# A change to a kernel

A Trainium2 kernel in Tile. Each change is traced through the code before it is run; then its result is given, and at the end why.

## The inputs

From the reference program:

~~~python
D_MODEL = 1024
BATCH = 1
SEQ = 1024
DEPTH = 2
CHUNK = 64
RMS_EPS = 1e-6
M_HEADS = 4
M_HEAD_DIM = D_MODEL // 4
M_WIDTH = M_HEADS * M_HEAD_DIM
CONV_K = 4
P_GROUPS = 4
P_WINDOWS = (2, 4, 8, 16)
P_GROUP_DIM = D_MODEL // 4
P_WIDTH = P_GROUPS * P_GROUP_DIM
A_IN = 3 * M_WIDTH + 2 * M_HEADS + 2 * P_WIDTH
A_OUT_IN = M_WIDTH + P_WIDTH
C_HEADS = 8
QK_NOPE = 128
QK_ROPE = 64
QK_HEAD = QK_NOPE + QK_ROPE
V_HEAD = 128
Q_LORA = 384
KV_LORA = 256
C_WIDTH = C_HEADS * V_HEAD
C_IN = Q_LORA + KV_LORA + QK_ROPE + C_WIDTH
ROPE_THETA = 10000.0
Q_BLOCK = 128
N_A = (DEPTH + 1) // 2
N_C = DEPTH // 2
kernel_name = 'hybrid_mlstm_pool_mla_stream'
_drawn_inputs = setup_inputs
def setup_inputs(seed: int = 0) -> dict:
    key = jax.random.key(seed)
    ks = list(jax.random.split(key, 32))
    f32 = jnp.float32
    def normal(shape, scale):
        return jax.random.normal(ks.pop(), shape, f32) * scale
    def gain(shape):
        return 1.0 + normal(shape, 0.02)
    x = normal((BATCH, SEQ, D_MODEL), 1.0)
    offsets = jax.random.randint(ks.pop(), (BATCH, 1), 0, 64) * CHUNK
    positions = (offsets + jnp.arange(SEQ)[None, :]).astype(jnp.int32)
    a_b_if = jnp.concatenate([normal((N_A, M_HEADS), 0.1),
                              jnp.linspace(3.0, 6.0, M_HEADS)[None, :] + normal((N_A, M_HEADS), 0.1)], axis=-1)
    return {
        'x': x,
        'positions': positions,
        'a_norm_g': gain((N_A, D_MODEL)),
        'a_w_in': normal((N_A, D_MODEL, A_IN), D_MODEL ** -0.5),
        'a_b_if': a_b_if,
        'a_conv_w': normal((N_A, CONV_K, M_WIDTH), CONV_K ** -0.5),
        'a_conv_b': normal((N_A, M_WIDTH), 0.02),
        'a_w_q': normal((N_A, M_HEADS, M_HEAD_DIM, M_HEAD_DIM), M_HEAD_DIM ** -0.5),
        'a_w_k': normal((N_A, M_HEADS, M_HEAD_DIM, M_HEAD_DIM), M_HEAD_DIM ** -0.5),
        'a_w_v': normal((N_A, M_HEADS, M_HEAD_DIM, M_HEAD_DIM), M_HEAD_DIM ** -0.5),
        'a_head_norm_g': gain((N_A, M_WIDTH)),
        'a_skip': gain((N_A, M_WIDTH)),
        'a_pool_w': normal((N_A, P_GROUPS, P_GROUP_DIM, P_GROUP_DIM), P_GROUP_DIM ** -0.5),
        'a_pool_scale': 1.0 + normal((N_A, P_WIDTH), 0.1),
        'a_w_out': normal((N_A, A_OUT_IN, D_MODEL), A_OUT_IN ** -0.5),
        'c_norm_g': gain((N_C, D_MODEL)),
        'c_w_in': normal((N_C, D_MODEL, C_IN), D_MODEL ** -0.5),
        'c_q_norm_g': gain((N_C, Q_LORA)),
        'c_kv_norm_g': gain((N_C, KV_LORA)),
        'c_w_uq': normal((N_C, Q_LORA, C_HEADS * QK_HEAD), Q_LORA ** -0.5),
        'c_w_ukv': normal((N_C, KV_LORA, C_HEADS * (QK_NOPE + V_HEAD)), KV_LORA ** -0.5),
        'c_qn_g': gain((N_C, QK_HEAD)),
        'c_kn_g': gain((N_C, QK_HEAD)),
        'c_w_out': normal((N_C, C_WIDTH, D_MODEL), C_WIDTH ** -0.5),
    }
def setup_inputs(seed=0):
    import zlib
    import numpy as np
    out = dict(_drawn_inputs(seed))
    spreads = {}
    factors = {'a_norm_g': 3.109,
     'a_conv_b': 4.9,
     'a_head_norm_g': 8.0,
     'a_skip': 8.0,
     'c_norm_g': 8.0,
     'c_q_norm_g': 8.0,
     'c_kv_norm_g': 8.0,
     'c_qn_g': 8.0,
     'c_kn_g': 8.0}
    for name, (base, spread) in spreads.items():
        noise = np.random.default_rng([zlib.crc32(name.encode()), seed]).standard_normal(out[name].shape)
        drawn = base * np.exp(spread * noise) if base else spread * noise
        out[name] = __import__('jax').numpy.asarray(drawn.astype(out[name].dtype))
    for name, factor in factors.items():
        out[name] = (out[name] * factor).astype(out[name].dtype)
    return out
~~~

## The kernel

This version passes the check below. Parts that the changes do not touch are left out, as marked.

~~~python
import numpy as np
from contextlib import ExitStack
import concourse.bacc as bacc
import concourse.bass as bass
import concourse.tile as tile
from concourse import mybir
from concourse.bass_utils import run_bass_kernel_spmd
from concourse.masks import make_identity
F32 = mybir.dt.float32
F32R = mybir.dt.float32r
I32 = mybir.dt.int32
AF = mybir.ActivationFunctionType
ALU = mybir.AluOpType
PSUM = bass.MemoryType.PSUM
DRAM = bass.MemoryType.DRAM
AX = mybir.AxisListType
P = 128
S = 1024
D = 1024
NT = S // P
KD = D // P
HALF = 512
EPS = 1e-6
M_HEADS = 4
HD = 256
WINDOWS = (2, 4, 8, 16)
C_HEADS = 8
NOPE = 128
ROPE = 64
QKH = NOPE + ROPE
# ... lines 31 to 34 left out
A_XM, A_OM, A_GATE, A_ZM, A_XP, A_ZP = 0, 1024, 2048, 2056, 3080, 4104
# ... lines 36 to 42 left out
PAD = 15
TRI = (0, 512, 896, 1152, 1280)
# ... lines 45 to 52 left out
    for _ in range(n):
# ... lines 54 to 64 left out
def hybrid(tc, ins, consts, out, dbg=None):
# ... lines 66 to 69 left out
def _hybrid(ctx, tc, nc, ins, consts, out, dbg):
    V, A, G, T, SY = nc.vector, nc.scalar, nc.gpsimd, nc.tensor, nc.sync
    x_in = ins["x"][0]
    out_d = out[0]
    def pool(name, bufs=1, **kw):
        return tc.tile_pool(name=name, bufs=bufs, reuse_waits="tile", **kw)
    cp = ctx.enter_context(tc.tile_pool(name="const", bufs=1))
    dp = ctx.enter_context(tc.tile_pool(name="dram", bufs=1, space=DRAM))
    pmm = ctx.enter_context(tc.tile_pool(name="pmm", bufs=5, space=PSUM))
    ptr = ctx.enter_context(tc.tile_pool(name="ptr", bufs=3, space=PSUM))
    y_d = dp.tile([2 * D, S], F32, name="y_d")
    x1_d = dp.tile([S, D], F32, name="x1_d")
    rr_d = dp.tile([M_HEADS, 2, TRI[4]], F32, name="rr_d")
    z_d = dp.tile([D, S], F32, name="z_d")
    oz_d = dp.tile([D, S], F32, name="oz_d")
# ... lines 85 to 91 left out
    at = 0
    pieces = []
    def add_rows(name, ap, n):
        nonlocal at
        pieces.append((at, n, ap))
        col[name] = at
        at += n
    add_rows("conv_w", ins["a_conv_w"][0].rearrange("c (k p) -> (c k) p", p=P), 32)
    add_rows("conv_b", ins["a_conv_b"].rearrange("o (k p) -> (o k) p", p=P), 8)
    add_rows("head_g", ins["a_head_norm_g"].rearrange("o (k p) -> (o k) p", p=P), 8)
    add_rows("skip", ins["a_skip"].rearrange("o (k p) -> (o k) p", p=P), 8)
    add_rows("pool_s", ins["a_pool_scale"].rearrange("o (k p) -> (o k) p", p=P), 8)
    add_rows("c_norm_g", ins["c_norm_g"].rearrange("o (k p) -> (o k) p", p=P), 8)
    add_rows("q_norm_g", ins["c_q_norm_g"].rearrange("o (k p) -> (o k) p", p=P), QL_T)
    add_rows("kv_norm_g", ins["c_kv_norm_g"].rearrange("o (k p) -> (o k) p", p=P), KVL_T)
    add_rows("qn_g", ins["c_qn_g"][:, 0:NOPE], 1)
    add_rows("kn_g", ins["c_kn_g"][:, 0:NOPE], 1)
    cols = cp.tile([P, P], F32, name="cols")
    def load_columns():
        G.memset(rows[:], 0.0)
        for r0, n, ap in pieces:
            SY.dma_start(rows[r0:r0 + n, :], ap)
        cols_ps = ptr.tile([P, 512], F32, name="cols_ps", tag="tr")
        T.transpose(cols_ps[:, 0:P], rows[:], ident[:])
# ... lines 116 to 119 left out
    def split(hi, lo, src, hi_eng="pool"):
        if hi_eng == "pool":
            i = G.tensor_scalar(hi, src, 1.0, 1.0, ALU.mult, ALU.mult)
        elif hi_eng == "act":
            i = A.copy(hi, src)
# ... lines 125 to 127 left out
    def split_scaled(hi, lo, src, scale):
        A.activation(hi, src, AF.Copy if isinstance(scale, float) else AF.Identity, scale=scale)
        V.scalar_tensor_tensor(lo, src, scale, hi.bitcast(F32), ALU.mult, ALU.subtract)
    def split_psum(hi, lo, src):
        A.copy(hi, src)
        V.tensor_tensor(lo, src, hi.bitcast(F32), ALU.subtract)
    def mm3(acc, terms, start=True, stop=True):
        n = len(terms)
        for i, ((lh, ll), (rh, rl)) in enumerate(terms):
            T.matmul(acc, lh, rh, start=start and i == 0, stop=False)
            T.matmul(acc, lh, rl, start=False, stop=False)
            T.matmul(acc, ll, rh, start=False, stop=stop and i == n - 1)
    wpool = {}
    def wload(shape, src, hi_eng="pool", own=None, into=None):
        n = int(np.prod(shape[1:]))
        queue = wpool.get("queue", SY)
        wp, WN, nst, nsp = wpool["now"] if own is None else own
        sp_, nst = wpool.get("stage", (wp, nst)) if own is None else (wp, nst)
        st = sp_.tile([P, WN], F32, name="w_st", tag="w_st", bufs=nst)
# ... lines 147 to 151 left out
        hi = wp.tile([P, WN], F32R, name="w_hi", tag="w_hi", bufs=nsp)
# ... lines 153 to 161 left out
        if wpool.pop("behind", None):
# ... lines 163 to 165 left out
    def rstd_of(dst, ssq, n):
        V.tensor_scalar(dst, ssq, 1.0 / n, EPS, ALU.mult, ALU.add)
        shape = list(dst.shape)
        G.tensor_tensor(dst, dst, mhalf[:shape[0], 0:1].to_broadcast(shape), ALU.pow)
    mhalf = cp.tile([P, 1], F32, name="mhalf")
    V.memset(mhalf[:], -0.5)
    w_in = ins["a_w_in"][0]
    wctx = ExitStack()
    wpool["now"] = (wctx.enter_context(pool("weights")), 4 * (HD + 8), 2, 3)
    xctx = ExitStack()
    hp = xctx.enter_context(pool("heads"))
    xp_ = xctx.enter_context(pool("xnT"))
    xnh = xp_.tile([P, KD, S], F32R, name="xnh")
    xnl = xp_.tile([P, KD, S], F32R, name="xnl")
    gt = hp.tile([P, NT, 8], F32, name="gt", bufs=1)
    bif = hp.tile([P, 8], F32, name="bif", bufs=1)
    emt = hp.tile([P, NT, 4], F32, name="emt", bufs=1)
    bs = hp.tile([P, NT, 4], F32, name="bs", bufs=1)
    wst = hp.tile([P, 4, 4], F32, name="wst", bufs=1)
    wint = hp.tile([P, 4, 4], F32, name="wint", bufs=1)
    pcorr = hp.tile([P, 4, 16], F32, name="pcorr", bufs=1)
    vones = hp.tile([P, 2], F32, name="vones", bufs=1)
    vzero = hp.tile([P, 2], F32, name="vzero", bufs=1)
    def om_weights(h):
        width = HD + (8 if h == M_HEADS - 1 else 0)
        c0 = A_OM + h * HD
        res = []
        for kk in range(2):
            wh, wl = wload([P, 4, width], w_in[kk * 512:(kk + 1) * 512, c0:c0 + width].rearrange("(k p) n -> p k n", p=P))
            res += [(wh[:, k, :], wl[:, k, :]) for k in range(4)]
        return res
    def om_tile(h, sig, ws, j):
        width = HD + (8 if h == M_HEADS - 1 else 0)
        sl = slice(j * P, (j + 1) * P)
        ps = pmm.tile([P, 512], F32, name="om_ps", tag="mm")
        mm3(ps[:, 0:width], [((xnh[:, k, sl], xnl[:, k, sl]), ws[k]) for k in range(KD)])
        A.activation(sig[:, j, :], ps[:, 0:HD], AF.Sigmoid)
        if width > HD:
            V.tensor_tensor(gt[:, j, :], ps[:, HD:width], bif[:], ALU.add)
    def new_sig():
        sig = hp.tile([P, NT, HD], F32, name="sig", tag="sig", bufs=1)
        return sig
    with pool("xload") as tp:
        gbc = tp.tile([P, D], F32, name="gbc", bufs=1)
        xts = []
        def load_x(j):
            xt = tp.tile([P, D], F32, name="x_t", tag="x_t", bufs=8)
# ... lines 213 to 221 stand in the diff
        SY.dma_start(pcorr[:].rearrange("p g w -> p (g w)"), consts["pool_corr"].to_broadcast([P, 64]))
        V.memset(vones[:, 0:1], 1.0)
        V.memset(vones[:, 1:2], 0.0)
        V.memset(vzero[:], 0.0)
        sig3 = new_sig()
        def x_norm(j):
            xt = xts[j]
            rs = tp.tile([P, 1], F32, name="x_rs", tag="x_rs", bufs=4)
            sq = tp.tile([P, D], F32, name="x_sq", tag="x_sq", bufs=1)
            A.activation(sq[:], xt[:], AF.Square, accum_out=rs[:])
            rstd_of(rs[:], rs[:], D)
            V.scalar_tensor_tensor(xt[:], xt[:], rs[:], gbc[:], ALU.mult, ALU.mult)
        def x_turn(j):
            xt = xts[j]
            js = slice(j * P, (j + 1) * P)
            for k0 in range(0, KD, 4):
                ps = ptr.tile([P, 512], F32, name="nt_ps", tag="tr")
                for k in range(4):
                    T.transpose(ps[:, k * P:(k + 1) * P], xt[:, (k0 + k) * P:(k0 + k + 1) * P], ident[:])
                split_psum(xnh[:, k0:k0 + 4, js], xnl[:, k0:k0 + 4, js], ps[:].rearrange("p (k t) -> p k t", t=P))
        x_norm(0)
        x_norm(1)
        for j in range(NT):
            if j + 2 < NT:
                x_norm(j + 2)
            x_turn(j)
            if j > 0:
                om_tile(M_HEADS - 1, sig3, ws, j - 1)
            if j == 5:
                load_columns()
        om_tile(M_HEADS - 1, sig3, ws, NT - 1)
        wpool["behind"] = True
    def feat_w(c0):
        return wload([P, KD, P], w_in[:, c0:c0 + P].rearrange("(k p) n -> p k n", p=P))
    def feat_pieces(c0, use, w=None):
        wh, wl = w or feat_w(c0)
        for half in range(2):
            sl = slice(half * HALF, (half + 1) * HALF)
            ps = pmm.tile([P, 512], F32, name="fp_ps", tag="mm")
            mm3(ps[:], [((wh[:, k, :], wl[:, k, :]), (xnh[:, k, sl], xnl[:, k, sl])) for k in range(KD)])
            use(half, ps)
            yield
    def run(gen, n=10 ** 6):
        for _ in range(n):
            if next(gen, gen) is gen:
                return
    def y_store(row0, half, src):
        SY.dma_start(y_d[row0:row0 + P, half * HALF:(half + 1) * HALF], src)
    def xm_pieces(h, xm):
        V.memset(xm[:, :, 0:3], 0.0)
        for f in range(2):
            def use(half, ps):
                A.copy(xm[:, f, 3 + half * HALF:3 + (half + 1) * HALF], ps[:])
            yield from feat_pieces(A_XM + h * HD + f * P, use)
    def new_xm():
        xm = hp.tile([P, 2, 3 + S], F32, name="xm", tag="xm", bufs=1)
        return xm
    def conv(h, c, xm):
        t0 = c * HALF
        xc = hp.tile([P, 2, HALF], F32, name="xc", tag="xc", bufs=2)
        for f in range(2):
            ft = 2 * h + f
            acc = xc[:, f, :]
            A.activation(acc, xm[:, f, t0 + 3:t0 + 3 + HALF], AF.Identity,
                         bias=gcol("conv_b", ft), scale=gcol("conv_w", 3 * 8 + ft))
            for tap in range(3):
                V.scalar_tensor_tensor(acc, xm[:, f, t0 + tap:t0 + tap + HALF], gcol("conv_w", tap * 8 + ft),
                                       acc, ALU.mult, ALU.add)
            A.activation(acc, acc, AF.Silu)
        return xc
    def xp_pieces(g, x0s):
        for f in range(2):
            x0 = hp.tile([P, PAD + S], F32, name="px", tag="px", bufs=2)
            G.memset(x0[:, 0:PAD], 0.0)
            x0s.append(x0)
            def use(half, ps):
                A.copy(x0[:, PAD + half * HALF:PAD + (half + 1) * HALF], ps[:])
            yield from feat_pieces(A_XP + g * HD + f * P, use)
    def windows(g, x0s, half):
        w = WINDOWS[g]
        mh = hb.tile([P, 2, HALF], F32R, name="mh", tag="xh", bufs=2)
        ml = hb.tile([P, 2, HALF], F32R, name="ml", tag="xl", bufs=2)
        for f in range(2):
# ... lines 305 to 311 stand in the diff
            if half == 0:
                V.tensor_tensor(mean[:, 0:16], mean[:, 0:16], pcorr[:, g, :], ALU.mult)
            V.scalar_tensor_tensor(mean, mean, 1.0 / w, x0[:, PAD:], ALU.mult, ALU.subtract)
            split(mh[:, f, :], ml[:, f, :], mean)
# ... lines 316 to 322 stand in the diff
    def pool_out(g, f, wg, mixes, zs):
        fs = slice(f * P, (f + 1) * P)
        for half in range(2):
            mh, ml = mixes[half]
            ps = pmm.tile([P, 512], F32, name="pool_ps", tag="mm")
            mm3(ps[:], [((wg[0][:, k, fs], wg[1][:, k, fs]), (mh[:, k, :], ml[:, k, :])) for k in range(2)])
            z = zs[half]
            V.scalar_tensor_tensor(z[:], ps[:], gcol("pool_s", 2 * g + f), z[:], ALU.mult, ALU.mult)
            y_store(D + g * HD + f * P, half, z[:])
# ... lines 332 to 338 stand in the diff
                y_store(h * HD + f * P, c, y)
            yield from feat_pieces(A_ZM + h * HD + f * P, use, ws[f])
    def gate_math(gp):
        flat = "p j h -> p (j h)"
        i_v = gt[:, :, 0:4]
        f_v = gt[:, :, 4:8]
        def small(name, n=NT):
            t = gp.tile([P, n, 4], F32, name=name)
            return t
        a1, a2, a3, lf = small("g_a1"), small("g_a2"), small("g_a3"), small("g_lf")
        V.scalar_tensor_tensor(a1[:], f_v, -1.0, f_v, ALU.mult, ALU.max)
        A.activation(a1[:], a1[:], AF.Exp, scale=-1.0)
        V.tensor_scalar(a2[:], a1[:], 1.0, None, ALU.add)
        A.activation(a3[:], a2[:], AF.Ln)
        V.scalar_tensor_tensor(a1[:], a2[:], -1.0, a1[:], ALU.add, ALU.subtract)
        V.reciprocal(a2[:], a2[:])
        V.tensor_tensor(a1[:], a1[:], a2[:], ALU.mult)
        V.tensor_tensor(a3[:], a3[:], a1[:], ALU.subtract)
        V.scalar_tensor_tensor(lf[:], f_v, 0.0, a3[:], ALU.min, ALU.subtract)
        ones = gp.tile([P, P], F32, name="g_ones")
        tri = gp.tile([P, P], F32, name="g_tri")
        last = gp.tile([P, P], F32, name="g_last")
        G.memset(ones[:], 1.0)
        G.affine_select(tri[:], ones[:], [[1, P]], ALU.is_ge, 0.0, 0, -1)
        G.affine_select(last[:], ones[:], [[0, P]], ALU.is_equal, 0.0, 1 - P, 1)
        ps = ptr.tile([P, 512], F32, name="g_ps", tag="tr")
        T.matmul(ps[:, 0:32], tri[:], lf[:].rearrange(flat), start=True, stop=True)
        T.matmul(ps[:, 32:64], ones[:], lf[:].rearrange(flat), start=True, stop=True)
        floc = small("g_floc")
        tot = small("g_tot")
        V.tensor_copy(floc[:].rearrange(flat), ps[:, 0:32])
        V.tensor_copy(tot[:].rearrange(flat), ps[:, 32:64])
        base = small("g_base", NT + 1)
        V.memset(base[:, 0, :], 0.0)
        for j in range(NT):
            V.tensor_tensor(base[:, j + 1, :], base[:, j, :], tot[:, j, :], ALU.add)
        V.tensor_tensor(bs[:], i_v, floc[:], ALU.subtract)
        icopy = small("g_ic")
        V.tensor_copy(icopy[:], i_v)
        pr = ptr.tile([P, 512], F32, name="g_pr", tag="tr")
        T.transpose(pr[0:32, 0:P], icopy[:].rearrange(flat), ident[:])
        T.transpose(pr[0:32, P:2 * P], lf[:].rearrange(flat), ident[:])
        rowt = gp.tile([32, 2 * P], F32, name="g_row")
        V.tensor_copy(rowt[:], pr[0:32, 0:2 * P])
        mrow = gp.tile([32, P], F32, name="g_mrow")
        V.tensor_tensor_scan(mrow[:], rowt[:, P:2 * P], rowt[:, 0:P], -3.0e38, ALU.add, ALU.max)
        pc = ptr.tile([P, 512], F32, name="g_pc", tag="tr")
        T.transpose(pc[:, 0:32], mrow[:], ident[0:32, 0:32])
        mcol = small("g_mcol")
        V.tensor_copy(mcol[:].rearrange(flat), pc[:, 0:32])
        pe = ptr.tile([P, 512], F32, name="g_pe", tag="tr")
        T.matmul(pe[:, 0:32], last[:], mcol[:].rearrange(flat), start=True, stop=True)
        ends = small("g_ends")
        V.tensor_copy(ends[:].rearrange(flat), pe[:, 0:32])
        carry = small("g_carry", NT + 1)
        V.memset(carry[:, 0, :], 0.0)
        for j in range(NT):
            V.tensor_tensor(carry[:, j + 1, :], carry[:, j, :], tot[:, j, :], ALU.add)
            V.tensor_tensor(carry[:, j + 1, :], carry[:, j + 1, :], ends[:, j, :], ALU.max)
        V.tensor_tensor(a1[:], floc[:], carry[:, 0:NT, :], ALU.add)
        V.tensor_tensor(mcol[:], mcol[:], a1[:], ALU.max)
        A.activation(emt[:], mcol[:], AF.Exp, scale=-1.0)
        r = small("g_r")
        V.tensor_tensor(r[:], floc[:], mcol[:], ALU.subtract)
        rr = gp.tile([P, 4, 2, 10], F32, name="g_rr")
        for i in range(NT):
            c, ii = divmod(i, 4)
            n = 4 - ii
            bi = base[:, i, :].unsqueeze(1).broadcast_to([P, n, 4])
            V.tensor_tensor(a1[:, 0:n, :], base[:, i:i + n, :], bi, ALU.subtract)
            dst = rr[:, :, c, TRI[ii] // P:TRI[ii + 1] // P].rearrange("p h j -> p j h")
            V.tensor_tensor(dst, a1[:, 0:n, :], r[:, i:i + n, :], ALU.add)
        pq = ptr.tile([P, 512], F32, name="g_pq", tag="tr")
        T.transpose(pq[0:80, 0:P], rr[:].rearrange("p h c n -> p (h c n)"), ident[:])
        rrow = gp.tile([80, P], F32, name="g_rrow")
        V.tensor_copy(rrow[:], pq[0:80, 0:P])
        SY.dma_start(rr_d[:].rearrange("h c (n p) -> (h c n) p", p=P), rrow[:])
        for i in range(4):
            V.tensor_tensor(a1[:, i, :], base[:, 4, :], base[:, i, :], ALU.subtract)
            V.tensor_tensor(a2[:, i, :], base[:, 4 + i, :], base[:, 4, :], ALU.subtract)
        V.tensor_tensor(a1[:, 0:4, :], a1[:, 0:4, :], bs[:, 0:4, :], ALU.add)
        mb = carry[:, 4, :].unsqueeze(1).broadcast_to([P, 4, 4])
        V.tensor_tensor(a1[:, 0:4, :], a1[:, 0:4, :], mb, ALU.subtract)
        A.activation(wst[:], a1[:, 0:4, :], AF.Exp)
# ... lines 423 to 432 stand in the diff
            self.rb = hb.tile([P, TRI[4]], F32, name="rb", tag="rb", bufs=1)
            SY.dma_start(self.rb[:], rr_d[h:h + 1, c, :].to_broadcast([P, TRI[4]]))
        def split_x(self, src):
            xh = hb.tile([P, 2, HALF], F32R, name="xh", tag="xh", bufs=2)
            xl = hb.tile([P, 2, HALF], F32R, name="xl", tag="xl", bufs=2)
            for f in range(2):
                split(xh[:, f, :], xl[:, f, :], src[:, f, :])
            return xh, xl
        def v(self, xhl, wv):
            xh, xl = xhl
            vh = hb.tile([P, 4, HD + 2], F32R, name="vh", tag="vh", bufs=1)
            vl = hb.tile([P, 4, HD + 2], F32R, name="vl", tag="vl", bufs=1)
            V.tensor_copy(vh[:, :, HD:HD + 2], vones[:].unsqueeze(1).broadcast_to([P, 4, 2]))
            V.tensor_copy(vl[:, :, HD:HD + 2], vzero[:].unsqueeze(1).broadcast_to([P, 4, 2]))
            for jj in range(2):
                ps = pmm.tile([P, 512], F32, name="v_ps", tag="mm")
                for j2 in range(2):
                    js = slice((2 * jj + j2) * P, (2 * jj + j2 + 1) * P)
# ... lines 451 to 455 left out
        def kq(self, chl, wk, wq):
            ch, cl = chl
            self.qh = qh = hb.tile([P, 2, HALF], F32R, name="qh", tag="qh", bufs=1)
            self.ql = ql = hb.tile([P, 2, HALF], F32R, name="ql", tag="ql", bufs=1)
            self.kh = kh = hb.tile([P, 2, HALF], F32R, name="kh", tag="kh", bufs=1)
            self.kl = kl = hb.tile([P, 2, HALF], F32R, name="kl", tag="kl", bufs=1)
            if self.c == 0:
                self.kf = kf = hb.tile([P, 2, HALF], F32, name="kf", tag="hs", bufs=1)
            for f in range(2):
                fs = slice(f * P, (f + 1) * P)
                ps = pmm.tile([P, 512], F32, name="k_ps", tag="mm")
                mm3(ps[:], [((wk[0][:, k, fs], wk[1][:, k, fs]), (ch[:, k, :], cl[:, k, :])) for k in range(2)])
                if self.c == 0:
                    A.activation(kf[:, f, :], ps[:], AF.Copy, scale=HD ** -0.5)
# ... lines 470 to 472 left out
                ps = pmm.tile([P, 512], F32, name="q_ps", tag="mm")
                mm3(ps[:], [((wq[0][:, k, fs], wq[1][:, k, fs]), (ch[:, k, :], cl[:, k, :])) for k in range(2)])
                split_psum(qh[:, f, :], ql[:, f, :], ps[:])
        def decay(self):
            h, c, rb = self.h, self.c, self.rb
            for i in range(4):
                tr = slice(TRI[i], TRI[i + 1])
                A.activation(rb[:, tr], rb[:, tr], AF.Exp, bias=bs[:, 4 * c + i, h:h + 1])
                dg = rb[:, TRI[i]:TRI[i] + P]
                G.affine_select(dg, dg, [[1, P]], ALU.is_ge, 0.0, 0, -1)
        def scores(self):
            rb, kh, kl, qh, ql = self.rb, self.kh, self.kl, self.qh, self.ql
            self.sh = sh = hb.tile([P, TRI[4]], F32R, name="sh", tag="sh", bufs=1)
            self.sl = sl_ = hb.tile([P, TRI[4]], F32R, name="sl", tag="sl", bufs=1)
            for i in range(4):
                n = HALF - i * P
                ks = slice(i * P, (i + 1) * P)
                tr = slice(TRI[i], TRI[i + 1])
                ps = pmm.tile([P, 512], F32, name="s_ps", tag="mm")
                mm3(ps[:, 0:n], [((kh[:, k, ks], kl[:, k, ks]), (qh[:, k, i * P:], ql[:, k, i * P:])) for k in range(2)])
                V.tensor_tensor(rb[:, tr], ps[:, 0:n], rb[:, tr], ALU.mult)
                split(sh[:, tr], sl_[:, tr], rb[:, tr])
        def update(self):
            h, kf, vh, vl = self.h, self.kf, self.vh, self.vl
            sth = hb.tile([P, 2, HD + 2], F32R, name="sth", tag="sth", bufs=1)
            stl = hb.tile([P, 2, HD + 2], F32R, name="stl", tag="stl", bufs=1)
            kwh = hb.tile([P, 4, HD], F32R, name="kwh", tag="kh", bufs=1)
            kwl = hb.tile([P, 4, HD], F32R, name="kwl", tag="kl", bufs=1)
            for i in range(4):
                pt = ptr.tile([P, 512], F32, name="kT_ps", tag="tr")
                for f in range(2):
                    T.transpose(pt[:, f * P:(f + 1) * P], kf[:, f, i * P:(i + 1) * P], ident[:])
                split_scaled(kwh[:, i, :], kwl[:, i, :], pt[:, 0:HD], wst[:, i, h:h + 1])
            yield
            acc0 = pmm.tile([P, 512], F32, name="st0", tag="mm")
            acc1 = pmm.tile([P, 512], F32, name="st1", tag="mm")
            for i in range(4):
                for f, acc in enumerate((acc0, acc1)):
                    fs = slice(f * P, (f + 1) * P)
# ... lines 512 to 515 left out
        def outputs(self, sig):
            h, c, sh, sl_, vh, vl, qh, ql = self.h, self.c, self.sh, self.sl, self.vh, self.vl, self.qh, self.ql
            self.hs = hs = hb.tile([P, 4, HD], F32, name="hs", tag="hs", bufs=1)
            ssq = hb.tile([P, 4], F32, name="h_ssq", tag="h_ssq", bufs=2)
            for j in range(4):
                tj = 4 * c + j
                ps = pmm.tile([P, 512], F32, name="n_ps", tag="mm")
                terms = []
                for i in range(j + 1):
                    o = TRI[i] + (j - i) * P
                    terms.append(((sh[:, o:o + P], sl_[:, o:o + P]), (vh[:, i, :], vl[:, i, :])))
                mm3(ps[:, 0:HD + 2], terms)
                num = ps
                if self.state is not None:
                    sth, stl = self.state
                    pi = pmm.tile([P, 512], F32, name="i_ps", tag="mm")
                    js = slice(j * P, (j + 1) * P)
                    mm3(pi[:, 0:HD + 2], [((qh[:, k, js], ql[:, k, js]), (sth[:, k, :], stl[:, k, :])) for k in range(2)])
                    num = hb.tile([P, HD + 2], F32, name="num", tag="num", bufs=1)
                    A.activation(num[:], pi[:, 0:HD + 2], AF.Copy, scale=wint[:, j, h:h + 1])
                    V.tensor_tensor(num[:], ps[:, 0:HD + 2], num[:], ALU.add)
                den = num[:, HD:HD + 1]
                dn = hb.tile([P, 1], F32, name="dn", tag="dn", bufs=4)
# ... lines 539 to 541 left out
                V.scalar_tensor_tensor(hs[:, j, :], num[:, 0:HD], dn[:], sig[:, tj, :], ALU.mult, ALU.mult)
                sq = hb.tile([P, HD], F32, name="h_sq", tag="h_sq", bufs=1)
                A.activation(sq[:], hs[:, j, :], AF.Square, accum_out=ssq[:, j:j + 1])
            rs = hb.tile([P, 4], F32, name="h_rs", tag="h_rs", bufs=2)
# ... lines 546 to 548 left out
        def turn(self, xc):
            h, hs = self.h, self.hs
            for f in range(2):
                pt = ptr.tile([P, 512], F32, name="hT_ps", tag="tr")
                for j in range(4):
                    T.transpose(pt[:, j * P:(j + 1) * P], hs[:, j, f * P:(f + 1) * P], ident[:])
                V.scalar_tensor_tensor(xc[:, f, :], pt[:], gcol("head_g", 2 * h + f), xc[:, f, :], ALU.mult, ALU.add)
    def skip_scale(h, xc):
        for f in range(2):
            A.activation(xc[:, f, :], xc[:, f, :], AF.Copy, scale=gcol("skip", 2 * h + f))
    def head_w(name, h):
        return wload([P, 2, HD], ins[name][0, h].rearrange("(k p) n -> p k n", p=P))
    for h in reversed(range(M_HEADS)):
        g = h
        x0s = []
        fill = xp_pieces(g, x0s)
        xm = new_xm()
        run(xm_pieces(h, xm))
        xc0 = conv(h, 0, xm)
        c0 = Chunk(h, 0, None)
        x_0 = c0.split_x(xm[:, :, 3:3 + HALF])
        xc1 = conv(h, 1, xm)
        if h == M_HEADS - 1:
            sig = sig3
            run(fill, 2)
        else:
            sig = new_sig()
            ws = om_weights(h)
            for j in range(NT):
                om_tile(h, sig, ws, j)
        wv = head_w("a_w_v", h)
        c0.v(x_0, wv)
        ch_0 = c0.split_x(xc0)
        x_1 = c0.split_x(xm[:, :, 3 + HALF:3 + S])
        wq, wk = head_w("a_w_q", h), head_w("a_w_k", h)
# ... lines 584 to 586 left out
        run(fill, 1)
        c0.scores()
        upd = c0.update()
        run(upd, 1)
        run(fill, 1)
        run(upd)
        c0.outputs(sig)
        run(fill, 1)
# ... lines 595 to 601 left out
        run(fill)
        c1.kq(ch_1, wk, wq)
        skip_scale(h, xc1)
        wg = wload([P, 2, HD], ins["a_pool_w"][0, g].rearrange("(k p) n -> p k n", p=P))
        mixes = [windows(g, x0s, half) for half in range(2)]
        zs = []
        run(zp_pieces(g, 0, zs))
# ... lines 609 to 612 left out
        run(zp_pieces(g, 1, zs))
        pool_out(g, 1, wg, mixes, zs)
        c1.turn(xc1)
        if h > 0:
            run(zm_pieces(h, (xc0, xc1)))
    bctx.close()
    w_out = ins["a_w_out"][0]
    octx = ExitStack()
    op = octx.enter_context(pool("aout", side="right"))
    yctx = ExitStack()
    yps = [yctx.enter_context(pool("ain", side="right"))]
    order = [v for h in reversed(range(M_HEADS)) for v in (4 + h, h)]
    ys = {}
    def load_y(half, n):
        kp = order[n]
        yp = yps[0 if n < EARLY else 1]
        yh = yp.tile([P, 2, HALF], F32R, name="yh", tag=f"yh{n}", bufs=1)
        yl = yp.tile([P, 2, HALF], F32R, name="yl", tag=f"yl{n}", bufs=1)
        wload([P, 2, HALF], y_d[kp * 256:(kp + 1) * 256, half * HALF:(half + 1) * HALF].rearrange("(k p) t -> p k t", p=P), into=(yh, yl))
        ys[half, n] = (yh, yl)
    def load_wo(n, ch):
        kp = order[n]
        return wload([P, 2, HALF], w_out[kp * 256:(kp + 1) * 256, ch * HALF:(ch + 1) * HALF].rearrange("(k p) n -> p k n", p=P))
    wz = [feat_w(A_ZM + f * P) for f in range(2)]
# ... lines 637 to 641 left out
    run(zm0, 2)
    wo.append(load_wo(1, 0))
    run(zm0)
    xctx.close()
    yps.append(yctx.enter_context(pool("ain_b", side="right")))
    x1n_ctx = ExitStack()
    sctx = ExitStack()
    wpool["stage"] = (sctx.enter_context(pool("stage")), STAGE)
    def norm_stats(tp, srcs):
        ssq = tp.tile([P, 4], F32, name="nt_ssq", tag="nt_ssq", bufs=2)
        for j, xt in enumerate(srcs):
            sq = tp.tile([P, D], F32, name="nt_sq", tag="nt_sq", bufs=1)
            A.activation(sq[:], xt, AF.Square, accum_out=ssq[:, j:j + 1])
        rs = tp.tile([P, 4], F32, name="nt_rs", tag="nt_rs", bufs=2)
        rstd_of(rs[:], ssq[:], D)
        for j, xt in enumerate(srcs):
            V.tensor_scalar(xt, xt, rs[:, j:j + 1], None, ALU.mult)
    def norm_turn(srcs, gname, hi_of, lo_of):
        for k in range(KD):
            ps = ptr.tile([P, 512], F32, name="nt_ps", tag="tr")
            for j, xt in enumerate(srcs):
                T.transpose(ps[:, j * P:(j + 1) * P], xt[:, k * P:(k + 1) * P], ident[:])
            split_scaled(hi_of(k), lo_of(k), ps[:], gcol(gname, k))
    halves = []
    def x1_turn(half):
        hs_ = slice(half * HALF, (half + 1) * HALF)
        norm_turn([t[:] for t in halves[half]], "c_norm_g", lambda k: x1h[:, k, hs_], lambda k: x1l[:, k, hs_])
    for half in range(2):
        if half == 1:
            sctx.close()
            del wpool["stage"]
            x1p = x1n_ctx.enter_context(pool("x1n"))
# ... lines 674 to 676 left out
        halves.append(x1t)
        for ch in range(2):
            cs = slice(ch * HALF, (ch + 1) * HALF)
            pss = []
            for j in range(4):
                ps = pmm.tile([P, 512], F32, name="o_ps", tag="mm")
                pss.append(ps)
            for n in range(8):
# ... lines 685 to 687 left out
                wh, wl = wo.pop(0) if wo else load_wo(n, ch)
                if ch == 0 and n >= 4:
                    j = 4 * half + n - 4
                    xt = op.tile([P, D], F32, name="x1t", tag="x1t", bufs=8)
                    SY.dma_start(xt[:], x_in[j * P:(j + 1) * P, :])
                    x1t.append(xt)
                for j in range(4):
                    js = slice(j * P, (j + 1) * P)
                    mm3(pss[j][:], [((yh[:, k, js], yl[:, k, js]), (wh[:, k, :], wl[:, k, :])) for k in range(2)],
                        start=n == 0, stop=n == 7)
                if half == 0 and ch == 1:
# ... lines 699 to 711 left out
    CW = C_Z // 2
# ... lines 713 to 715 left out
    def u_weights(c0):
        ws = []
# ... lines 718 to 728 left out
    ws = u_weights(0)
# ... lines 730 to 743 left out
    def rope(rp, src, cg, sg, n, eng):
        shape = [P, n, ROPE]
        ra = rp.tile(shape, F32, name="rope_a", tag=f"rope_a{n}", bufs=1 if n == NT else 2)
        rb = rp.tile(shape, F32, name="rope_b", tag=f"rope_b{n}", bufs=1 if n == NT else 2)
# ... lines 748 to 819 left out
    def c_turn(half):
        hs_ = slice(half * HALF, (half + 1) * HALF)
# ... lines 822 to 827 left out
    def z_block(h):
        wh, wl = wload([P, KD, P], w_c[:, C_Z + h * P:C_Z + (h + 1) * P].rearrange("(k p) n -> p k n", p=P))
        for half in range(2):
            hs_ = slice(half * HALF, (half + 1) * HALF)
# ... lines 832 to 839 left out
    ws = u_weights(CW)
# ... lines 841 to 859 left out
    for src, dst in ((krh, kroh), (krl, krol)):
        for half in range(2):
# ... lines 862 to 870 left out
    def kv_head(h, res):
# ... lines 872 to 874 left out
        vh = kvp.tile([P, NT, P], F32R, name="vh2", tag="vh2", bufs=2)
        vl = kvp.tile([P, NT, P], F32R, name="vl2", tag="vl2", bufs=2)
# ... lines 877 to 880 left out
        for jj in range(4):
            j0 = 2 * jj
# ... lines 883 to 899 left out
        for half in range(2):
# ... lines 901 to 903 left out
            hs_ = slice(half * HALF, (half + 1) * HALF)
            split_scaled(knh[:, hs_], knl[:, hs_], ps[:], gcol("kn_g"))
            yield
        ps = ptr.tile([P, 512], F32, name="rk_ps", tag="tr")
# ... lines 908 to 920 left out
    with kctx:
# ... lines 922 to 924 left out
        def q_pair(hp2, res):
# ... lines 926 to 933 left out
            for half in range(2):
                raws, ros = [], []
                for j in range(4 * half, 4 * half + 4):
# ... lines 937 to 945 left out
                    rr = rope(ap_, raw[:, :, NOPE:QKH], cgq[:, j, :].unsqueeze(1).broadcast_to(sh3),
# ... lines 947 to 952 left out
                hs_ = slice(half * HALF, (half + 1) * HALF)
                for hh in range(2):
                    qnh, qnl, qro, _ = res[hh]
# ... lines 956 to 960 left out
                for hh in range(2):
                    qnh, qnl, qro, _ = res[hh]
# ... lines 963 to 970 left out
        def attend(h, q, kv):
# ... lines 972 to 974 left out
            def scores(jt):
                js = slice(jt * P, (jt + 1) * P)
                n = (jt + 1) * P
                cut = n if n <= HALF else ((jt + 2) // 2) * P
# ... lines 979 to 981 left out
                for b, (c0, c1) in enumerate(chunks):
                    ps = pmm.tile([P, 512], F32, name="s2_ps", tag="mm")
                    cs = slice(c0, c1)
                    w = c1 - c0
                    for i, (l, r_) in enumerate(((qnh, knh), (qnh, knl), (qnl, knh), (qro, kroh), (qro, krol))):
                        T.matmul(ps[:, 0:w], l[:, js], r_[:, cs], start=i == 0, stop=i == 4)
# ... lines 988 to 993 left out
                A.activation(sp[:, 0:n], sp[:, 0:n], AF.Exp, bias=mx[:, 2:3], scale=rq[:, jt:jt + 1], accum_out=mx[:, 3:4])
# ... lines 995 to 998 left out
            def turn(jt):
                grp, jj = divmod(jt, 2)
                sp = sps.pop(jt)
                for blk in range(jt // 4 + 1):
# ... lines 1003 to 1008 left out
                    ps = ptr.tile([P, 512], F32, name="pT_ps", tag="tr")
                    for i in range(nbk):
                        T.transpose(ps[:, i * P:(i + 1) * P], sp[:, (4 * blk + i) * P:(4 * blk + i + 1) * P], ident[:])
                    pv = ps[:, 0:nbk * P].rearrange("p (i t) -> p i t", t=P)
                    split_psum(pth[:, 0:nbk, jj, :], ptl[:, 0:nbk, jj, :], pv)
            def values(jt):
                grp = jt // 2
                ts_ = slice(grp * 2 * P, (grp + 1) * 2 * P)
                zt = ap_.tile([P, 2 * P], F32, name="z2", tag="z2", bufs=3)
                SY.dma_start(zt[:], z_d[h * P:(h + 1) * P, ts_])
                po = pmm.tile([P, 512], F32, name="po", tag="mm")
# ... lines 1020 to 1026 left out
                SY.dma_start(oz_d[h * P:(h + 1) * P, ts_], zt[:])
            return scores, turn, values
        later, after = [], []
        def turn_next():
# ... lines 1031 to 1034 left out
            if j % 2 == 1:
                after.append(lambda: values_(j))
        kv1 = kv_head(1, kvs.setdefault(1, []))
        q0 = q_pair(0, qs.setdefault(0, []))
        def ahead(h):
            if h == 0:
                yield from q0
                yield from kv1
            elif h + 1 < C_HEADS:
                yield from kv_head(h + 1, kvs.setdefault(h + 1, []))
                yield
            if h % 2 == 1 and h + 1 < C_HEADS:
                yield from q_pair((h + 1) // 2, qs.setdefault((h + 1) // 2, []))
            if h + 1 == C_HEADS:
                yield from out_ahead()
        def out_ahead():
            wh = lc.tile([P, OUT_AHEAD, D], F32R, name="woh", tag="cqh", bufs=1)
            wl = lc.tile([P, OUT_AHEAD, D], F32R, name="wol", tag="cql", bufs=1)
            oh = lc.tile([P, 2, S], F32R, name="oh0", tag="ckh", bufs=1)
            ol = lc.tile([P, 2, S], F32R, name="ol0", tag="ckl", bufs=1)
            for k in range(OUT_AHEAD):
                st = wq_own[0].tile([P, wq_own[1]], F32, name="wo_st", tag="w_st", bufs=1)
                SY.dma_start(st[:, 0:D], w_out[k * P:(k + 1) * P, :])
                split(wh[:, k, :], wl[:, k, :], st[:, 0:D])
                wo.append((wh[:, k, :], wl[:, k, :]))
                yield
                if k < 2:
                    st = ap_.tile([P, S], F32, name="o_st", tag="qro", bufs=3)
                    SY.dma_start(st[:], oz_d[k * P:(k + 1) * P, :])
                    split(oh[:, k, :], ol[:, k, :], st[:])
                    os_.append((oh[:, k, :], ol[:, k, :]))
                    yield
        w_out = ins["c_w_out"][0]
        wo, os_ = [], []
        run(kv1, 3)
        run(q0, 6)
        for h in range(C_HEADS):
# ... lines 1072 to 1078 left out
            for jt in range(NT):
                scores(jt)
                later.append((turn, values, jt))
# ... lines 1082 to 1086 left out
            for _ in fill:
# ... lines 1088 to 1092 left out
    with ExitStack() as octx:
        wpool["now"] = (octx.enter_context(pool("weights_o")), D, 4, KD - OUT_AHEAD)
        wpool["queue"] = A
        op = octx.enter_context(pool("cout"))
        for k in range(2, KD):
            if k >= OUT_AHEAD:
                wo.append(wload([P, D], w_out[k * P:(k + 1) * P, :]))
            st = op.tile([P, S], F32, name="os", bufs=2)
            A.dma_start(st[:], oz_d[k * P:(k + 1) * P, :])
            if k == 2:
                oh = lc.tile([P, S], F32R, name="oh2", tag="kroh", bufs=1)
                ol = lc.tile([P, S], F32R, name="ol2", tag="krol", bufs=1)
            else:
                oh = op.tile([P, S], F32R, name="oh", bufs=KD - 3)
# ... lines 1107 to 1124 stand in the diff
                if k == KD - 1:
                    V.tensor_tensor(xr[:, cs], ps[:], xr[:, cs], ALU.add)
                    SY.dma_start(out_d[js, cs], xr[:, cs])
_INS = ['x', 'positions', 'a_norm_g', 'a_w_in', 'a_b_if', 'a_conv_w', 'a_conv_b', 'a_w_q', 'a_w_k', 'a_w_v',
        'a_head_norm_g', 'a_skip', 'a_pool_w', 'a_pool_scale', 'a_w_out', 'c_norm_g', 'c_w_in', 'c_q_norm_g',
        'c_kv_norm_g', 'c_w_uq', 'c_w_ukv', 'c_qn_g', 'c_kn_g', 'c_w_out']
TC_KW = dict(schedule_with_timeline_sim=True)
def _consts():
    inv_freq = (10000.0 ** (-np.arange(0, ROPE, 2, dtype=np.float64) / ROPE)).astype(np.float32)
    corr = np.ones((4, 16), np.float32)
    for g, w in enumerate(WINDOWS):
        for t in range(w - 1):
            corr[g, t] = w / (t + 1.0)
    return {"inv_freq": inv_freq[None, :], "pool_corr": corr.reshape(1, 64)}
def kernel(**inputs):
    nc = bacc.Bacc("TRN2", target_bir_lowering=False, num_devices=1)
    arrays, ins, consts = {}, {}, {}
    for name in _INS:
        a = np.ascontiguousarray(inputs[name])
        arrays[f"in_{name}_dram"] = a
        ins[name] = nc.dram_tensor(f"in_{name}_dram", a.shape, mybir.dt.from_np(a.dtype), kind="ExternalInput").ap()
    for name, a in _consts().items():
        arrays[f"const_{name}_dram"] = a
        consts[name] = nc.dram_tensor(f"const_{name}_dram", a.shape, mybir.dt.from_np(a.dtype), kind="ExternalInput").ap()
    out = nc.dram_tensor("out_0_dram", (1, S, D), F32, kind="ExternalOutput").ap()
    with tile.TileContext(nc, **TC_KW) as tc:
        hybrid(tc, ins, consts, out)
    r = run_bass_kernel_spmd(nc, [arrays], core_ids=[0])
    return r.results[0]["out_0_dram"]
~~~

## The check

Each version is built for the chip and then run in the instruction-level simulator with its race detector on. The run must end, and the outputs must be finite and agree with the reference within bounds. A version can fail by a data race, a semaphore race, a deadlock, NaN or inf, wrong values, a read of memory that it has not written, or a refusal by the build. The simulator fills memory that was never written with NaN and refuses most reads of bytes that still belong to an earlier tile. Tile gives a tile its slot at its first write; tiles of one tag take their slots in the order in which the code first writes them, while other ready work may be reordered; a deadlock over slots is found when the kernel is built.

## Change 1, to the kernel above

~~~diff
--- before.py
+++ after.py
@@ -213,9 +213,17 @@
             SY.dma_start(xt[:], x_in[j * P:(j + 1) * P, :])
             xts.append(xt)
         load_x(0)
-        SY.dma_start(gbc[:], ins["a_norm_g"].to_broadcast([P, D]))
+        grow = tp.tile([1, D], F32, name="grow", bufs=1)
+        SY.dma_start(grow[:], ins["a_norm_g"])
+        one = tp.tile([1, P], F32, name="one", bufs=1)
+        V.memset(one[:], 1.0)
+        for half in range(2):
+            hs_ = slice(half * HALF, (half + 1) * HALF)
+            ps = ptr.tile([P, 512], F32, name="g_bc", tag="tr")
+            T.matmul(ps[:], one[:], grow[:, hs_], start=True, stop=True)
+            A.copy(gbc[:, hs_], ps[:])
+        ws = om_weights(M_HEADS - 1)
         load_x(1)
-        ws = om_weights(M_HEADS - 1)
         SY.dma_start(bif[:], ins["a_b_if"].to_broadcast([P, 8]))
         for j in range(2, NT):
             load_x(j)
@@ -305,7 +313,7 @@
             x0 = x0s[f][:, half * HALF:half * HALF + PAD + HALF]
             src, at, step = x0, 0, 1
             while step < w:
-                dst = hp.tile([P, PAD + HALF], F32, name="pa", tag="pa", bufs=2)
+                dst = hp.tile([P, PAD + HALF], F32, name="pa", tag="pa", bufs=1)
                 G.tensor_tensor(dst[:, at + step:], src[:, at + step:], src[:, at:PAD + HALF - step], ALU.add)
                 src, at, step = dst, at + step, 2 * step
             mean = src[:, PAD:]
@@ -316,7 +324,7 @@
         return mh, ml
     def zp_pieces(g, f, zs):
         def use(half, ps):
-            z = hp.tile([P, HALF], F32, name="zp", tag="z", bufs=3)
+            z = hp.tile([P, HALF], F32, name="zp", tag="z", bufs=1)
             A.activation(z[:], ps[:], AF.Silu)
             zs.append(z)
         yield from feat_pieces(A_ZP + g * HD + f * P, use)
@@ -332,7 +340,7 @@
     def zm_pieces(h, xcs, ws=(None, None)):
         for f in range(2):
             def use(c, ps):
-                z = hp.tile([P, HALF], F32, name="z", tag="z", bufs=3)
+                z = hp.tile([P, HALF], F32, name="z", tag="z", bufs=1)
                 A.activation(z[:], ps[:], AF.Silu)
                 y = xcs[c][:, f, :]
                 V.tensor_tensor(y, y, z[:], ALU.mult)
@@ -423,10 +431,11 @@
         V.tensor_tensor(a2[:, 0:4, :], a2[:, 0:4, :], r[:, 4:8, :], ALU.add)
         V.tensor_tensor(a2[:, 0:4, :], a2[:, 0:4, :], mb, ALU.add)
         A.activation(wint[:], a2[:, 0:4, :], AF.Exp)
-    with pool("gates") as gp:
-        gate_math(gp)
     bctx = ExitStack()
+    gate_math(bctx.enter_context(pool("gates")))
     hb = bctx.enter_context(pool("mlstm", side="right"))
+    hb.tile([P, TRI[4]], F32, name="rb", tag="rb", bufs=1)
+    hb.tile([P, HD + 2], F32, name="num", tag="num", bufs=1)
     class Chunk:
         def __init__(self, h, c, state):
             self.h, self.c, self.state = h, c, state
@@ -1107,18 +1116,19 @@
                 ol = op.tile([P, S], F32R, name="ol", bufs=KD - 3)
             split(oh[:], ol[:], st[:])
             os_.append((oh, ol))
-        for j0 in range(0, NT, 2):
-            parts = [(j, ch) for j in (j0, j0 + 1) for ch in range(2)]
+        for j0 in range(0, NT, 4):
+            parts = [(j, ch) for j in range(j0, j0 + 4) for ch in range(2)]
             xrs, pss = {}, {}
-            for j in (j0, j0 + 1):
+            for j in range(j0, j0 + 4):
                 xrs[j] = op.tile([P, D], F32, name="x1r", bufs=4)
-                SY.dma_start(xrs[j][:], x1_d[j * P:(j + 1) * P, :])
+                A.dma_start(xrs[j][:], x1_d[j * P:(j + 1) * P, :])
             steps = [(k, p) for k in range(KD) for p in parts] if j0 == 0 else [(k, p) for p in parts for k in range(KD)]
             for k, (j, ch) in steps:
                 js = slice(j * P, (j + 1) * P)
                 cs = slice(ch * HALF, (ch + 1) * HALF)
                 if k == 0:
-                    pss[j, ch] = pmm.tile([P, 512], F32, name="f_ps", tag="mm")
+                    bank, tag = (pmm, "mm") if len(pss) < 5 else (ptr, "tr")
+                    pss[j, ch] = bank.tile([P, 512], F32, name="f_ps", tag=tag)
                 ps, xr = pss[j, ch], xrs[j]
                 mm3(ps[:], [((os_[k][0][:, js], os_[k][1][:, js]), (wo[k][0][:, cs], wo[k][1][:, cs]))],
                     start=k == 0, stop=k == KD - 1)
~~~

### Trace

1. The diff, hunk by hunk.
- Hunk 1: the broadcast DMA into `gbc` is replaced by a load into `grow` [1, 1024], a memset of `one` [1, 128], two matmuls into `g_bc` (pool `ptr`, tag "tr") and two ScalarE copies into `gbc`. `om_weights(3)` moves ahead of `load_x(1)`.
- Hunk 2: tag "pa" in `windows`, bufs 2 to 1.
- Hunk 3: tag "z" in `zp_pieces`, bufs 3 to 1.
- Hunk 4: tag "z" in `zm_pieces`, bufs 3 to 1.
- Hunk 5: pool "gates" stays open until `bctx.close()`; two unwritten `hb.tile` calls, tags "rb" and "num".
- Hunk 6: the final loop takes 4 row tiles per group; `x1r` loads move to the ScalarE queue; accumulators come from `pmm` "mm" (first 5) and `ptr` "tr" (last 3).

2. Hunk 1, operands and writers. `ins["a_norm_g"]` is [1, 1024], the shape of `grow`; both are F32, so the SP DMA has no cast. `T.matmul(ps[:], one[:], grow[:, hs_], start=True, stop=True)` has lhsT [1, 128] and rhs [1, 512], both in SBUF at partition 0. The output is [128, 512] fp32, 2 KiB per partition, one bank. `one` is written by `V.memset(one[:], 1.0)` and `grow` by its DMA before the matmul. ScalarE may read PSUM. Half 0 fills `gbc[:, 0:512]`, half 1 fills `gbc[:, 512:1024]`, so `x_norm` reads a fully written `gbc`. Are "tr" slots held too long? Two of three are taken, each freed by its `A.copy`, which needs only its own matmul. Each output is 1.0 times the gain, one term.

3. Hunk 1, moved weights. `om_weights(3)` makes two `wload` calls against `wpool["now"]`, with 2 staging slots and 3 split slots: two are enough. Its splits read their staging tiles, not `xts`. The body of `wload` is partly left out. The move changes only the issue order on the SP queue.

4. Hunk 2, the loop by hand. The head loop is `for h in reversed(range(M_HEADS))` with `g = h`, so the first call is `windows(3, x0s, 0)` with `w = 16`, f = 0.
- Trip 1: src = `x0` (tag "px"), at = 0, step = 1. dst = pa#1; `G.tensor_tensor(dst[:, 1:], src[:, 1:], src[:, 0:526], add)`. pa#1 takes the single slot at this write. Then src = pa#1, at = 1, step = 2.
- Trip 2: 2 < 16, dst = pa#2; writes `dst[:, 3:]`, reads pa#1 `[:, 3:]` and `[:, 1:525]`.
- Trips 3 and 4 (step 4, 8): pa#3 reads pa#2, pa#4 reads pa#3.

5. Can pa#2 get a slot? Each `hp.tile(...)` call makes a new tile, and a tile's slot is released after all its accessors. The trip 2 instruction is the first write of pa#2, so it needs a slot of tag "pa". The only slot belongs to pa#1, and the same instruction is a reader of pa#1 through `src`. The release of pa#1 depends on that instruction finishing, and the instruction cannot start without the slot. With bufs=2 the two tiles alternated: pa#3 needed only trip 2 done. With bufs=1 the cycle has length one and no schedule breaks it. It arises for w = 16, 8 and 4; only g = 0 (w = 2, one trip) escapes. This is a deadlock over slots, found at build.

6. Hunks 3 and 4, tag "z". `run(zp_pieces(g, 1, zs))` writes z for half 0, then z for half 1, each by `A.activation(z[:], ps[:], AF.Silu)`. The reader of the first is in `pool_out`: `V.scalar_tensor_tensor(z[:], ps[:], ..., z[:], ...)` and `y_store`. The second z needs the slot of the first, whose readers are written later in the code. Do those readers depend on the second z? Half 0 of `pool_out` needs `mixes[0]`, `wg` and an "mm" slot. The stalled `fp_ps` holds one of five "mm" slots, so `pool_ps` can take another, and the VectorE and SP work can be placed before the stalled activation. The printed lines show no forced cycle here; lines 609 to 612, between the two `zp_pieces` runs, are left out. In `zm_pieces` each z is read at once by `V.tensor_tensor(y, y, z[:], ALU.mult)`, which frees it before the next write. At most a possible second stall, later than step 5, since `mixes` comes from `windows`.

7. Hunk 5, space and unwritten tiles. The gate tiles now live beside "mlstm". Per partition: `ones`, `tri`, `last` 512 B each, `g_row` 1024 B, `g_mrow` and `g_rrow` 512 B each, `g_rr` 320 B, about twelve small tiles of 128 to 144 B: near 5.5 KiB. Hunks 2 to 4 free one "pa" slot (527 × 4 = 2108 B) and two "z" slots (4096 B), about 6 KiB. Hunk 1 adds 4096 + 512 B only during "xload". The full total needs left-out lines and cannot be formed; the net change in the head phase is about zero. Closing order: `bctx.close()` closes "mlstm" then "gates", before `xctx.close()`. The two bare `hb.tile` calls are never written, and a slot is given at first write, so they take none; sizes match the later `rb` [P, 1280] and `num` [P, 258].

8. Hunk 6, slots. j0 = 0 gives 8 parts. At k = 0, `len(pss)` runs 0 to 4 for (0,0), (0,1), (1,0), (1,1), (2,0): five "mm" slots of five. Then (2,1), (3,0), (3,1) take three "tr" slots of three. All 8 banks are open until k = 7, each accumulator in its own bank with `start=k == 0`. Does anything needed before k = 7 want PSUM? The printed `split` and weight loads use SBUF only. For j0 = 4 `pss` is reset; parts run one after another and reuse banks freed by the `V.tensor_tensor(xr[:, cs], ps[:], ...)` of group one.

9. Hunk 6, `x1r`. Four tiles in four slots for j = 0..3; j = 4..7 wait for the stores `SY.dma_start(out_d[js, cs], xr[:, cs])`. Those loads sit on the ScalarE queue after all `oz_d` and weight loads in code order, and group one's stores need earlier loads, their splits, the matmuls and the VectorE adds, but none of those later loads. A plain F32 DMA from ScalarE is legal. Rows 0 to 1023 and both column halves are each stored once.

10. Weighing. Step 5 is certain on every schedule: one GpSimd instruction both reads the holder of the only "pa" slot and needs that slot. Step 6 is a possible later stall of the same kind. A refusal for space is not shown by step 7, where growth is offset. The build is expected to stop with a slot deadlock at the second trip of `windows` for g = 3.

Verdict before the run: it deadlocks (chance of passing: 2 in 100).

### Result

The version deadlocked.

~~~text
DeadlockException: Deadlock detected!
Tile px_2328 (needed by I-2329, InstMemset from kernel.py::303) is waiting for a slot of tag 'px' (without tag= or offset=, a tile's tag is its name) of pool 'heads' (bufs=2); all of that tag's slots are held by px_811, px_988.
Tile pa_1347 (needed by I-1348, InstTensorTensor from kernel.py::317) is waiting for a slot of tag 'pa' (without tag= or offset=, a tile's tag is its name) of pool 'heads' (bufs=1); all of that tag's slots are held by pa_1345.
Tile xm_3234 (needed by I-3235, InstMemset from kernel.py::279) is waiting for a slot of tag 'xm' (without tag= or offset=, a tile's tag is its name) of pool 'heads' (bufs=1); all of that tag's slots are held by xm_1842.
Tile vh_2217 (needed by I-2219, InstTensorCopy from kernel.py::454) is waiting for a slot of tag 'vh' (without tag= or offset=, a tile's tag is its name) of pool 'mlstm' (bufs=1); all of that tag's slots are held by vh_1243.
Tile vl_2218 (needed by I-2220, InstTensorCopy from kernel.py::455) is waiting for a slot of tag 'vl' (without tag= or offset=, a tile's tag is its name) of pool 'mlstm' (bufs=1); all of that tag's slots are held by vl_1244.
Tile zp_1451 (needed by I-1452, InstActivation from kernel.py::328) is waiting for a slot of tag 'z' of pool 'heads' (bufs=1); all of that tag's slots are held by zp_1424.
Tile w_hi_1779 (needed by I-1782, InstTensorScalarPtr from kernel.py::122) is waiting for a slot of tag 'w_hi' (without tag= or offset=, a tile's tag is its name) of pool 'weights' (bufs=3); all of that tag's slots are held by w_hi_1338, w_hi_1625, w_hi_1715.
Tile w_st_1902 (needed by I-1905, InstDMACopy from kernel.py::160) is waiting for a slot of tag 'w_st' (without tag= or offset=, a tile's tag is its name) of pool 'weights' (bufs=2); all of that tag's slots are held by w_st_1778, w_st_1844.
[cut]
~~~

## Trying a fix

Step 5 found it: `pa_1347`, wanted by I-1348 at line 317, waits for the one "pa" slot, held by `pa_1345`. Alternate trips need a second slot; the "z" slot supplies one for 64 bytes more, keeping the change's space saving.

~~~diff
--- before.py
+++ after.py
@@ -314,5 +314,5 @@
             src, at, step = x0, 0, 1
             while step < w:
-                dst = hp.tile([P, PAD + HALF], F32, name="pa", tag="pa", bufs=1)
+                dst = hp.tile([P, PAD + HALF], F32, name="pa", tag="pa" if step in (1, 4) else "z", bufs=1)
                 G.tensor_tensor(dst[:, at + step:], src[:, at + step:], src[:, at:PAD + HALF - step], ALU.add)
                 src, at, step = dst, at + step, 2 * step
~~~

Steps 1 and 4 write "pa", steps 2 and 8 write "z", so source and destination never share a slot, and each slot's last reader precedes its next write. The "z" slot grows from 2048 to about 2112 bytes, against 2112 for restoring "pa". The remaining risks are the total space beside "gates", and the single "z" slot, whose wait in `zp_pieces` should end once `mixes` exist; lines 609 to 612 stay unseen. Chance of passing: 80 in 100.

The patched version passed the check.

The pass confirms that giving alternate trips another slot removes the deadlock, and that one "z" slot suffices beside it; the patched version was not run on a chip. The patch cures the fault and keeps `bufs=1` on all three lines. It gives up some overlap: the additions in `windows` now also wait for readers of "z" tiles. The other hunks passed together, and none was tested alone.

## Why change 1 failed

The rule, from Tile's slot handling and borne out by the deadlock and the pass: a tile takes its slot at its first write and keeps it until all its accessors have finished. Where that reader is the instruction asking for the slot, no order resolves the wait. Before the change, `bufs=2` let source and destination alternate, so each trip needed only the tile written two trips earlier to be released.

On a chip. The build stops while the instructions are being ordered, so no program exists and nothing reaches a chip.

The trace in hindsight. Step 5 decided it: the build stopped at the wait it named, and separating source from destination was enough for a pass. Step 6's doubt is settled for the patched version: with `bufs=1` on "z" still in place the build finds no deadlock, so the stall on "z" in the message followed from the "pa" stall. Step 7's rough space balance is not measured, but the patched version, about 64 bytes larger in "z", fits. Hunks 1, 5 and 6 stand unchanged in the passing version, in line with steps 2, 7, 8 and 9. Steps 3, 6 and 7 rested partly on left-out lines, as they stated.

To carry over. When a change lowers `bufs` on a tag, check whether one instruction reads an earlier tile of that tag while first writing a new one, as in `src = dst` loops. Such a loop needs two slots once it runs a second trip, of one tag or of two tags used in turn.
